# A change to a kernel

A Trainium2 kernel in Tile for eight cores. Each change is traced through the code before it is run; then its result is given, and at the end why.

## The inputs

From the reference program:

~~~python
D_MODEL = 1024
BATCH = 1
SEQ = 1024
DEPTH = 1
HEAD_DIM = 64
RWKV_HEADS = 8
RWKV_WIDTH = RWKV_HEADS * HEAD_DIM
ATT_HEADS = 8
ATT_WIDTH = ATT_HEADS * HEAD_DIM
IDX_HEADS = 8
IDX_DIM = 64
DECAY_RANK = 64
AAA_RANK = 64
GATE_RANK = 128
MAX_TOPK = 256
Q_BLOCK = 128
ROPE_THETA = 10000.0
D_FF = ((8 * D_MODEL // 3 + 255) // 256) * 256
NORM_EPS = 1e-6
LNX_EPS = 64e-5
RWKV_COLS = 3 * RWKV_WIDTH + DECAY_RANK + AAA_RANK + GATE_RANK
ATT_COLS = 3 * ATT_WIDTH
IDX_COLS = IDX_HEADS * IDX_DIM + IDX_DIM + IDX_HEADS
GATE_COLS = 2 * D_MODEL
IN_COLS = RWKV_COLS + ATT_COLS + IDX_COLS + GATE_COLS
kernel_name = "hybrid_rwkv7_dsa_gated_block"
_drawn_inputs = setup_float32
def setup_float32(seed: int = 0) -> dict:
    key = jax.random.key(0)
    ks = jax.random.split(key, 24)
    nrm = lambda k, shape, s: jax.random.normal(k, shape, jnp.float32) * s
    return {
        "x": jax.random.normal(ks[0], (BATCH, SEQ, D_MODEL), jnp.float32),
        "norm1_g": 1.0 + nrm(ks[1], (D_MODEL,), 0.05),
        "w_in": nrm(ks[2], (D_MODEL, IN_COLS), D_MODEL ** -0.5),
        "tshift_mu": jax.random.uniform(ks[3], (RWKV_COLS,), jnp.float32),
        "w_decay_up": nrm(ks[4], (DECAY_RANK, RWKV_WIDTH), 0.5 * DECAY_RANK ** -0.5),
        "w0": nrm(ks[5], (RWKV_WIDTH,), 0.5),
        "a_up": nrm(ks[6], (AAA_RANK, RWKV_WIDTH), 0.5 * AAA_RANK ** -0.5),
        "a0": nrm(ks[7], (RWKV_WIDTH,), 0.5),
        "g_up": nrm(ks[8], (GATE_RANK, RWKV_WIDTH), GATE_RANK ** -0.5),
        "k_k": 0.85 + nrm(ks[9], (RWKV_WIDTH,), 0.05),
        "k_a": 1.0 + nrm(ks[10], (RWKV_WIDTH,), 0.05),
        "r_k": nrm(ks[11], (RWKV_HEADS, HEAD_DIM), 0.1),
        "lnx_g": 1.0 + nrm(ks[12], (RWKV_WIDTH,), 0.05),
        "lnx_b": nrm(ks[13], (RWKV_WIDTH,), 0.01),
        "w_o_rwkv": nrm(ks[14], (RWKV_WIDTH, D_MODEL), RWKV_WIDTH ** -0.5),
        "w_o_att": nrm(ks[15], (ATT_WIDTH, D_MODEL), ATT_WIDTH ** -0.5),
        "w_out": nrm(ks[16], (D_MODEL, D_MODEL), D_MODEL ** -0.5),
        "norm2_g": 1.0 + nrm(ks[17], (D_MODEL,), 0.05),
        "w_ffn_in": nrm(ks[18], (D_MODEL, 2 * D_FF), D_MODEL ** -0.5),
        "w_ffn_out": nrm(ks[19], (D_FF, D_MODEL), D_FF ** -0.5),
        "normf_g": 1.0 + nrm(ks[20], (D_MODEL,), 0.05),
    }
def setup_float32(seed=0):
    import zlib
    import numpy as np
    out = dict(_drawn_inputs(seed))
    spreads = {}
    factors = {'w_decay_up': 2.862, 'k_k': 50.771, 'k_a': 2.728, 'lnx_g': 3.531, 'lnx_b': 25.071}
    for name, (base, spread) in spreads.items():
        noise = np.random.default_rng([zlib.crc32(name.encode()), seed]).standard_normal(out[name].shape)
        drawn = base * np.exp(spread * noise) if base else spread * noise
        out[name] = __import__('jax').numpy.asarray(drawn.astype(out[name].dtype))
    for name, factor in factors.items():
        out[name] = (out[name] * factor).astype(out[name].dtype)
    return out
def setup_inputs():
    return {k: jnp.asarray(v).astype(jnp.bfloat16) for k, v in setup_float32(0).items()}
~~~

## The kernel

This version passes the check below. Parts that the changes do not touch are left out, as marked.

~~~python
import numpy as np
import ml_dtypes
from concourse import mybir
import concourse.bass as bass
from concourse.kernels.custom_comms import mesh
BF = mybir.dt.bfloat16
F32 = mybir.dt.float32
AF = mybir.ActivationFunctionType
OP = mybir.AluOpType
AX = mybir.AxisListType
_ALL = ("core_a", "core_b", "hbm")
_GROUPS = [list(range(8))]
NEG = -1e30
TOPK = 256
N_BISECT = 12
NCHUNK = 8
NFI0 = 4
OFF_A = 1
C_DECAY = float(np.exp(-0.5))
def input_shard_spec():
    return {
        "w_decay_up": (None, _ALL),
# ... lines 23 to 32 left out
def _bf(a):
    return np.ascontiguousarray(np.asarray(a, np.float32).astype(ml_dtypes.bfloat16))
def _tables():
# ... lines 36 to 65 left out
    tie = np.stack([-(key // 256) * 256 * 2.0 ** -100, -(key % 256) * 2.0 ** -100])
    flag = np.where(np.arange(1024) < TOPK, -1e29, 0.0).astype(np.float32)
    rown = np.concatenate([cs * 0.125, flag[:, None]], axis=1).astype(np.float32)
    small = np.tile(np.concatenate([np.arange(1, 9), 2.0 ** -np.arange(N_BISECT + 1)]).astype(np.float32)[None, :], (128, 1))
    return _bf(cbf), _bf(ropek), _bf(cb), _bf(tie), rown, small
def kernel(tc, ins, outs):
    nc = tc.nc
    V, S, G, T = nc.vector, nc.scalar, nc.gpsimd, nc.tensor
    out = outs[0]
    SYNC = mybir.DependencyInfo(mybir.DependencyClass.Sync, mybir.DependencyReason.DATA)
# ... lines 76 to 85 left out
    with ExitStack() as es:
# ... lines 87 to 93 left out
        NB = {"a": 3, "b": 4, "c": 1}
        def psf(t="a"):
            return pp.tile([128, 512], F32, name="psf", tag=t, bufs=NB[t])
        def psh(t="a"):
            return pp.tile([128, 1024], BF, name="psh", tag=t, bufs=NB[t])
        def sbp(which):
            def f(shape, dt, name, tag=None, bufs=None):
                return pools[which].tile(shape, dt, name=name, tag=tag or name, **({} if bufs is None else {"bufs": bufs}))
            return f
        sb = sbp("b")
        def cst(shape, dt, name, tag=None):
            return cp.tile(shape, dt, name=name, tag=tag or name)
# ... lines 106 to 125 left out
        def bigdma(out, in_):
            i = dma(out=out, in_=in_)
            if len(big) >= 2:
                tc.add_manual_dep(i.ins, big[-2].ins.name, SYNC, reason="pace")
            big.append(i)
            return i
        def wchunk():
            return wst.tile([128, 8, 512], BF, name="wch", tag="w")
        def wcols(c0):
            t = wchunk()
            src = w_in[:, c0:c0 + 512].rearrange("(k p) n -> p k n", p=128)
            for i in range(2):
                bigdma(t[:, 4 * i:4 * i + 4, :], src[:, 4 * i:4 * i + 4, :])
            return t
# ... lines 140 to 193 left out
        def load_fi(i, t=None):
            t = t if t is not None else wchunk()
            for u in range(2):
                bigdma(t[:, :, 256 * u:256 * (u + 1)],
                       ins["w_ffn_in"][:, 2816 * u + 256 * i:2816 * u + 256 * (i + 1)].rearrange("(k p) n -> p k n", p=128))
            w_fi.append(t)
# ... lines 200 to 215 left out
        def pow_rsqrt(dst, src):
            n = src.shape[1]
            G.tensor_tensor(dst, src, nh[:, 0:n], OP.pow)
        def mean_rstd(src, name):
            ssq = cst([128, 2], F32, name + "s")
            jk = sb([128, 1024], BF, "junk")
            S.activation(jk[:, 0:512], src[:, 0:512], AF.Square, accum_out=ssq[:, 0:1])
            S.activation(jk[:, 512:1024], src[:, 512:1024], AF.Square, accum_out=ssq[:, 1:2])
            ms = cst([128, 1], F32, name + "m")
            V.scalar_tensor_tensor(ms[:], ssq[:, 0:1], 1.0, ssq[:, 1:2], OP.mult, OP.add)
            V.tensor_scalar(ms[:], ms[:], 1.0 / 1024, 1e-6, OP.mult, OP.add)
            rs = cst([128, 1], F32, name + "r")
            pow_rsqrt(rs[:], ms[:])
            return rs
        def gather(dst, src, pattern="R p f -> S p R f", kind="repeat"):
            with tc.collective(replica_groups=_GROUPS, shared_outs=[dst], sems=1) as cc:
                (recv,) = cc.sems
                inc = cc.remote_dma_broadcast_einops(dst, src, remote_sem=recv, **{kind: pattern})
                cc.wait_inc(recv, inc, acquire=[dst])
        ssq = [cst([128, 1], F32, "ssq%d" % i) for i in range(9)]
        rs_ = [cst([128, 1], F32, "rs%d" % i) for i in range(9)]
        def norm_rows(x, i):
            jk = sa([128, 1024], BF, "junk", tag=("thwd", "shw")[i % 2])
            if i in (4,):
                V.scalar_tensor_tensor(jk[:], x, 1.0, x, OP.mult, OP.mult, accum_out=ssq[i][:])
            else:
                S.activation(jk[:], x, AF.Square, accum_out=ssq[i][:])
            V.tensor_scalar(ssq[i][:], ssq[i][:], 1.0 / 1024, 1e-6, OP.mult, OP.add)
            pow_rsqrt(rs_[i][:], ssq[i][:])
# ... lines 245 to 317 left out
        def own_proj(w, width=512):
            p = psf("b")
            for k in range(8):
                T.matmul(p[:, 0:width], uo[:, k, :], w[:, k, 0:width], start=(k == 0), stop=(k == 7))
            return p
        cosq = rown[:, 0:32].unsqueeze(1).to_broadcast([128, 8, 32])
        sinq = rown[:, 32:64].unsqueeze(1).to_broadcast([128, 8, 32])
        def rope_q(p, name, tag=None):
            v4_ = p[:].rearrange("p (h two d) -> p h two d", h=8, two=2)
            x1, x2 = v4_[:, :, 0, :], v4_[:, :, 1, :]
            r = sb([128, 8, 2, 32], BF, name, tag)
            t = [sb([128, 8, 32], BF, "rpq%d" % i, tag="sr%d" % i) for i in range(4)]
            V.tensor_tensor(t[0][:], x1, cosq, OP.mult)
            V.tensor_tensor(t[1][:], x2, sinq, OP.mult)
            V.tensor_tensor(t[2][:], x1, sinq, OP.mult)
            V.tensor_tensor(t[3][:], x2, cosq, OP.mult)
            V.tensor_tensor(r[:, :, 0, :], t[0][:], t[1][:], OP.subtract)
            V.tensor_tensor(r[:, :, 1, :], t[2][:], t[3][:], OP.add)
            return r
        def head_t(src, name):
            dst = sb([64, 8, 128], BF, name)
            p = psh("b")
            for h in range(8):
                T.transpose(p[0:64, h * 128:(h + 1) * 128], src[:, h, :, :].rearrange("p a b -> p (a b)"), ident)
            S.copy(dst[:].rearrange("p h t -> p (h t)"), p[0:64, :])
            return dst
        def gen_rwkv():
# ... lines 345 to 362 left out
            def shift(g, dst):
                t1 = sb([128, 8, 128], BF, "t1w", tag="t1w%d" % g)
                src = pg[:, :, g, :]
                muc = pc[:, 6 + g:7 + g]
                V.tensor_scalar(t1[:], src, om[:, 6 + g:7 + g], None, OP.mult)
                V.scalar_tensor_tensor(dst[:, :, 1:128], src[:, :, 0:127], muc, t1[:, :, 1:128], OP.mult, OP.add)
                V.scalar_tensor_tensor(dst[:, 1:8, 0:1], src[:, 0:7, 127:128], muc, t1[:, 1:8, 0:1], OP.mult, OP.add)
                V.tensor_copy(dst[:, 0, 0:1], t1[:, 0, 0:1])
# ... lines 371 to 441 left out
            AR = sb([128, 4, 2, 128], BF, "AR")
            v4 = lambda t: t[:].rearrange("p (n t) -> p n t", n=4)
            be = sb([128, 512], BF, "be")
# ... lines 445 to 454 left out
            XT = sb([128, 8, 128], BF, "XT")
            Tm = [sb([128, 8, 128], BF, "Tm%d" % i) for i in range(2)]
            TT = [sb([128, 8, 128], BF, "TT%d" % i) for i in range(2)]
# ... lines 458 to 460 left out
            def hs(n):
                return slice(64 * (n // 4), 64 * (n // 4) + 64)
            def cs(n):
                return slice((n % 4) * 128, (n % 4 + 1) * 128)
# ... lines 465 to 484 left out
            def amask(l):
                for g in range(2):
                    gs = slice(4 * g, 4 * g + 4)
                    (G if l > 1 else V).tensor_tensor(AmT[l][:, gs, :], XT[:, gs, :], b4(lev[l]), OP.mult)
            for l in range(1, 4):
                amask(l)
            GR = sb([128, 8, 384], BF, "GR")
# ... lines 492 to 503 left out
            for l in range(1, 6):
                am = AmT[l]
                nxt = 1 - cur
                Q = [sb([128, 4, 128], BF, "Qs%d" % g, bufs=2) for g in range(2)]
# ... lines 508 to 543 left out
            VT = sb([128, 4, 128], BF, "VT", tag="exPe")
            BST = sb([128, 4, 128], BF, "BST", tag="exPi")
            KST = sb([128, 4, 128], BF, "KST", tag="qm")
            RHS = sb([128, 8, 2, 64], BF, "RHS", tag="mk1")
# ... lines 548 to 561 left out
            def vt(n):
                return VT[:, n % 4, 64 * (n // 4):64 * (n // 4) + 64]
# ... lines 564 to 577 left out
            yield
            gl = sb([128, 8, 64], BF, "gl", tag="exPs")
            V.tensor_tensor(gl[:], pgt[:].rearrange("p (n c) -> p n c", n=8), lng[:, 0:1, :].to_broadcast([128, 8, 64]), OP.mult)
            yield
            gs_ = sb([128, 8, 64], BF, "gs_", tag="be")
            S.copy(gs_[:].rearrange("p n c -> p (n c)"), pgt[:])
            pbn = psf()
            for n4 in range(4):
                T.matmul(pbn[:, 2 * n4:2 * n4 + 2], rkm[:, n4 * 128:(n4 + 1) * 128], rkc[:], start=True, stop=True)
            yield
            bon = sb([128, 8], F32, "bon")
            V.tensor_copy(bon[:], pbn[:, 0:8])
            h2 = sb([128, 8, 64], BF, "h2", tag="ka")
            for h in range(2):
                G.tensor_tensor(h2[:, 4 * h:4 * h + 4, :], VT[:, :, 64 * h:64 * h + 64],
                                bon[:].rearrange("p (n h) -> p n h", h=2)[:, :, h].unsqueeze(2).to_broadcast([128, 4, 64]), OP.mult)
            G.tensor_tensor(h2[:], h2[:], lng[:, 1:2, :].to_broadcast([128, 8, 64]), OP.add)
            G.tensor_tensor(h2[:], h2[:], gs_[:], OP.mult)
            yield
            WU = sb([128, 8, 128], BF, "WU", tag="shw")
            for g in range(2):
                p = psf()
                for i in range(4):
                    n = 4 * g + i
                    T.matmul(p[:, i * 128:(i + 1) * 128], TTf[:, n, :], RHS[:, n].rearrange("p a b -> p (a b)"), start=True, stop=True)
                (S.copy if g else V.tensor_copy)(WU[:, 4 * g:4 * g + 4, :].rearrange("p a b -> p (a b)"), p[:])
            MT = sb([64, 16, 64], BF, "MT", tag="thwd")
            NN = [sb([64, 8, 64], BF, "NN%d" % g, tag="Tm%d" % g) for g in range(2)]
            RT = sb([64, 8, 128], BF, "RT", tag="t1w0")
            YL = sb([128, 8, 64], F32, "YL", tag="sgd")
            for g in range(2):
                hb = slice(64 * g, 64 * g + 64)
                for e in range(2):
                    pmn = psf()
                    eb = slice(64 * e, 64 * e + 64)
                    for i in range(4):
                        n = 4 * g + i
                        c8 = 2 * i + e
                        cm = slice(i * 64, (i + 1) * 64)
                        cn = slice(256 + i * 64, 320 + i * 64)
                        T.matmul(pmn[0:64, cm], WU[eb, n, 0:64], BST[eb, i, hb], start=True, stop=False)
                        T.matmul(pmn[0:64, cm], idsel[g], dpc[:, c8, :], start=False, stop=True)
                        T.matmul(pmn[0:64, cn], BST[eb, i, hb], WU[eb, n, 64:128], start=True, stop=False)
                        T.matmul(pmn[0:64, cn], KST[eb, i, hb], VT[eb, i, hb], start=False, stop=True)
                    mtv = MT[:].rearrange("p (n e) c -> p n e c", e=2)[:, 4 * g:4 * g + 4, e, :]
                    nnv = NN[g][:].rearrange("p (n e) c -> p n e c", e=2)[:, :, e, :]
                    S.copy(mtv, pmn[0:64, 0:256].rearrange("p (n c) -> p n c", n=4))
                    V.tensor_copy(nnv, pmn[0:64, 256:512].rearrange("p (n c) -> p n c", n=4))
            St = sb([64, 16, 64], BF, "St", tag="t1w1")
            V.memset(St[:, 0, :], 0.0)
            V.tensor_copy(St[:, 1, :], NN[0][:, 0, :])
            for c in range(1, 15):
                p = psf()
                T.matmul(p[0:64, 0:64], ident[0:64, 0:64], NN[c // 8][:, c % 8, :], start=True, stop=False)
                T.matmul(p[0:64, 0:64], MT[:, c, :], St[:, c, :], start=False, stop=True)
                S.copy(St[:, c + 1, :], p[0:64, 0:64])
            for g in range(2):
                prt = psf()
                for i in range(4):
                    n = 4 * g + i
                    cc = slice(i * 128, (i + 1) * 128)
                    T.matmul(prt[0:64, cc], WU[:, n, 0:64], GR[:, n, 0:128], start=True, stop=False)
                    T.matmul(prt[0:64, cc], idsel[g], AR[:, i, 1, :], start=False, stop=True)
                S.copy(RT[:, 4 * g:4 * g + 4, :].rearrange("p a b -> p (a b)"), prt[0:64, :])
            pyl = psf()
            for n in range(8):
                cc = slice(n * 64, (n + 1) * 64)
                T.matmul(pyl[:, cc], GR[:, n, 0:128], WU[:, n, 64:128], start=True, stop=False)
                T.matmul(pyl[:, cc], GR[:, n, 256:384], vt(n), start=False, stop=True)
            S.copy(YL[:].rearrange("p n c -> p (n c)"), pyl[:])
            ysend = sb([128, 8, 64], BF, "ysend", tag="rkv0")
            for g in range(2):
                gs = slice(4 * g, 4 * g + 4)
                py = psf()
                for i in range(4):
                    n = 4 * g + i
                    for e in range(2):
                        T.matmul(py[64 * e:64 * e + 64, i * 64:(i + 1) * 64], RT[:, n, 64 * e:64 * e + 64], St[:, 2 * n + e, :],
                                 start=True, stop=True)
                yv = sb([128, 4, 64], F32, "yv", tag="t1r", bufs=2)
                V.tensor_tensor(yv[:], py[:, 0:256].rearrange("p (n c) -> p n c", n=4), YL[:, gs, :], OP.add)
                ysq = sb([128, 4, 64], F32, "ysq", tag="Qs0", bufs=2)
                S.activation(ysq[:], yv[:], AF.Square)
                sm = sb([128, 4], F32, "sm", bufs=2)
                V.tensor_reduce(sm[:], yv[:], AX.X, OP.add)
                mean = sb([128, 4], F32, "mean", bufs=2)
                V.tensor_scalar(mean[:], sm[:], 1.0 / 64, None, OP.mult)
                m2 = sb([128, 4], F32, "m2", bufs=2)
                V.tensor_tensor(m2[:], mean[:], mean[:], OP.mult)
                sqs = sb([128, 4], F32, "sqs", bufs=2)
                V.tensor_reduce(sqs[:], ysq[:], AX.X, OP.add)
                var = sb([128, 4], F32, "var", bufs=2)
                V.scalar_tensor_tensor(var[:], sqs[:], 1.0 / 64, m2[:], OP.mult, OP.subtract)
                V.tensor_scalar(var[:], var[:], 0.0, 64e-5, OP.max, OP.add)
                rstd = sb([128, 4], F32, "rstd", bufs=2)
                pow_rsqrt(rstd[:], var[:])
                yc = sb([128, 4, 64], F32, "yc", tag="Qs1", bufs=2)
                V.tensor_tensor(yc[:], yv[:], mean[:].unsqueeze(2).to_broadcast([128, 4, 64]), OP.subtract)
                V.tensor_tensor(yc[:], yc[:], gl[:, gs, :], OP.mult)
                V.tensor_tensor(yc[:], yc[:], rstd[:].unsqueeze(2).to_broadcast([128, 4, 64]), OP.mult)
                V.tensor_tensor(ysend[:, gs, :], yc[:], h2[:, gs, :], OP.add)
            gather(yrecv[:], ysend[:], "R P S F -> S P R F", "rearrange")
        st = {}
        def gen_kv():
            sb = sbp("b")
            kvs = sb([128, 8, 64], BF, "kvs", tag="kvs")
            vsend = sb([128, 8, 64], BF, "vsend")
            for n4 in range(2):
                p = psf("b")
                for i in range(4):
                    for k in range(8):
                        T.matmul(p[:, i * 128:(i + 1) * 128], uT[:, 4 * n4 + i, k, :], wkv[:, k, :], start=(k == 0), stop=(k == 7))
                yield
                pv = p[:].rearrange("p (i c) -> p i c", i=4)
                S.copy(kvs[:, 4 * n4:4 * n4 + 4, :], pv[:, :, 0:64])
                S.copy(vsend[:, 4 * n4:4 * n4 + 4, :], pv[:, :, 64:128])
            kvr = sb([128, 8, 2, 32], BF, "kvr")
            kv5 = kvs[:].rearrange("p n (two d) -> p n two d", two=2)
            cosk, sink = ropek[:, :, 0:32], ropek[:, :, 32:64]
            tk4 = sb([128, 4, 8, 32], BF, "tk4", tag="ge")
            tk = [tk4[:, i] for i in range(4)]
            V.tensor_tensor(tk[0], kv5[:, :, 0, :], cosk, OP.mult)
            V.tensor_tensor(tk[1], kv5[:, :, 1, :], sink, OP.mult)
            V.tensor_tensor(tk[2], kv5[:, :, 0, :], sink, OP.mult)
            V.tensor_tensor(tk[3], kv5[:, :, 1, :], cosk, OP.mult)
            V.tensor_tensor(kvr[:, :, 0, :], tk[0], tk[1], OP.subtract)
            V.tensor_tensor(kvr[:, :, 1, :], tk[2], tk[3], OP.add)
            kT = head_t(kvr, "kT")
            karr = cst([64, 8, 1024], BF, "karr", tag="uT")
            gather(karr[:], kT[:].rearrange("p n t -> p (n t)"))
            varr = cst([128, 8, 512], BF, "varr", tag="wer")
            gather(varr[:], vsend[:].rearrange("p n t -> p (n t)"))
            yield
            st["karr"], st["varr"] = karr, varr
            yield "kv"
            q_ = rope_q(own_proj(w_q), "qq", "qi")
            st["qT"] = head_t(q_, "qT")
            yield
        def gen_att():
            qi = rope_q(own_proj(w_qi), "qi")
            awx = cst([128, 8], F32, "awx")
            S.activation(awx[:], wix[:], AF.Abs)
            sgx = cst([128, 8], F32, "sgx")
            S.activation(sgx[:], wix[:], AF.Sign)
            qiT = sb([128, 4, 128], BF, "qiT", tag="pT0")
            p = psh("b")
            for j in range(4):
                T.transpose(p[:, j * 128:(j + 1) * 128], qi[:, 2 * j:2 * j + 2, :, :].rearrange("p h a b -> p (h a b)"), ident)
            S.copy(qiT[:].rearrange("p h t -> p (h t)"), p[:, 0:512])
            yield
            yield "qi"
            dsg = sb([128, 8, 128], BF, "dsg")
            for h in (0, 2, 3, 4, 6, 7):
                V.tensor_scalar(dsg[:, h, :], ident, sgx[:, h:h + 1], None, OP.mult)
            Bm2 = sb([128, 2], F32, "Bm2")
            sco = sb([128, 1024], F32, "sco")
            s16 = sb([128, 1024], BF, "s16")
            for hf in range(2):
                sc_ = psf("c")
                prevs = None
                for j in range(5):
                    new = []
                    if j < 4:
                        for e in range(2):
                            p = psf("b")
                            T.matmul(p[:].rearrange("p (r t) -> p r t", r=4), qiT[64 * e:64 * e + 64, j, :],
                                     pg[64 * e:64 * e + 64, 4 * hf:4 * hf + 4, 2, :], start=True, stop=True)
                            new.append(p)
                    for n_, (lw, sr) in enumerate(prevs or []):
                        T.matmul(sc_[:], lw, sr[:], start=(j == 1 and n_ == 0), stop=False)
                    prevs = []
                    for e, p in enumerate(new):
                        h = 2 * j + e
                        use_act = h not in (1, 5)
                        sr = sb([128, 512], BF, "sr", tag="sr%d" % (h % 4))
                        if use_act:
                            S.activation(sr[:], p[:], AF.Relu, scale=awx[:, h:h + 1])
                        else:
                            V.tensor_scalar(sr[:], p[:], 0.0, wix[:, h:h + 1], OP.max, OP.mult)
                        prevs.append((dsg[:, h, :] if use_act else ident, sr))
                    yield
                T.matmul(sc_[:], ones[0:2, :], tie[:, 512 * hf:512 * hf + 512], start=False, stop=True)
                V.tensor_reduce(Bm2[:, hf:hf + 1], sc_[:], AX.X, OP.max, apply_absolute_value=True)
                V.tensor_tensor(sco[:, 512 * hf:512 * hf + 512], sc_[:], cb[:, 512 * hf:512 * hf + 512], OP.add)
                S.copy(s16[:, 512 * hf:512 * hf + 512], sco[:, 512 * hf:512 * hf + 512])
                yield
            yield
            yield "sc"
            bmx = sb([128, 1], F32, "bmx")
            V.tensor_tensor(bmx[:], Bm2[:, 0:1], Bm2[:, 1:2], OP.max)
            V.tensor_scalar(bmx[:], bmx[:], 1.001, 1e-20, OP.mult, OP.add)
            wc = sb([128, N_BISECT + 1], F32, "wc")
            V.tensor_scalar(wc[:], small[:, 8:9 + N_BISECT], bmx[:], None, OP.mult)
            mid = sb([128, 1], F32, "mid", bufs=2)
            V.memset(mid[:], 0.0)
            gej = sb([128, 1024], BF, "gej", tag="ge")
            for i in range(N_BISECT):
                cnt = sb([128, 1], F32, "cnt", bufs=2)
                V.tensor_scalar(gej[:], s16[:], mid[:], None, OP.is_ge, OP.add, accum_out=cnt[:])
                sg = sb([128, 1], F32, "sg", bufs=2)
                V.tensor_scalar(sg[:], cnt[:], float(TOPK), -0.5, OP.is_ge, OP.add)
                md2 = sb([128, 1], F32, "mid", bufs=2)
                V.scalar_tensor_tensor(md2[:], sg[:], wc[:, i:i + 1], mid[:], OP.mult, OP.add)
                mid = md2
                if i % 2:
                    yield
            lo = sb([128, 1], F32, "lo")
            V.tensor_tensor(lo[:], mid[:], wc[:, N_BISECT:N_BISECT + 1], OP.subtract)
            hi = sb([128, 1], F32, "hi")
            V.tensor_tensor(hi[:], mid[:], wc[:, N_BISECT:N_BISECT + 1], OP.add)
            chi = sb([128, 1], F32, "chi")
            geb = sb([128, 1024], BF, "geb", tag="pT0")
            ge = sb([128, 1024], F32, "ge")
            V.tensor_scalar(geb[:], s16[:], hi[:], None, OP.is_ge, OP.add, accum_out=chi[:])
            V.scalar_tensor_tensor(ge[:], geb[:], NEG, sco[:], OP.mult, OP.add)
            m8 = sb([128, 8], F32, "m8")
            V.max(m8[:], ge[:])
            rr = sb([128, 1], F32, "rr")
            V.tensor_scalar(rr[:], chi[:], -1.0, float(TOPK), OP.mult, OP.add)
            oh = sb([128, 8], F32, "oh")
            hit = sb([128, 1], F32, "hit")
            V.tensor_scalar(oh[:], small[:, 0:8], rr[:], None, OP.is_equal, OP.add, accum_out=hit[:])
            oh2 = sb([128, 8], F32, "oh2")
            thr = sb([128, 1], F32, "thr")
            V.scalar_tensor_tensor(oh2[:], oh[:], 1.0, m8[:], OP.mult, OP.mult, accum_out=thr[:])
            V.tensor_scalar(hit[:], hit[:], -1.0, 1.0, OP.mult, OP.add)
            V.scalar_tensor_tensor(thr[:], hit[:], lo[:], thr[:], OP.mult, OP.add)
            V.tensor_tensor(thr[:], thr[:], rown[:, 64:65], OP.add)
            mb = sb([128, 1024], BF, "mb", tag="kT")
            V.tensor_scalar(mb[:], sco[:], thr[:], NEG, OP.is_lt, OP.mult)
            yield "topk"
            karr, varr, qT = st["karr"], st["varr"], st["qT"]
            rsum = sb([128, 8, 2], F32, "rsum")
            pes, pTs, pss_ = {}, {}, {}
            def att_s(h):
                pS = [psf("b"), psf("b")]
                nm = sb([128, 2], F32, "nm", bufs=3)
                for hf in range(2):
                    cc = slice(512 * hf, 512 * hf + 512)
                    T.matmul(pS[hf][:], qT[:, h, :], karr[:, h, cc], start=True, stop=False)
                    T.matmul(pS[hf][:], ident, mb[:, cc], start=False, stop=True)
                    V.tensor_reduce(nm[:, hf:hf + 1], pS[hf][:], AX.X, OP.max, negate=True)
                nmx = sb([128, 1], F32, "nmx", bufs=3)
                V.tensor_tensor(nmx[:], nm[:, 0:1], nm[:, 1:2], OP.min)
                pe = sb([128, 1024], BF, "pe", tag=("ge", "sco")[h % 2])
                for hf in range(2):
                    S.activation(pe[:, 512 * hf:512 * hf + 512], pS[hf][:], AF.Exp, bias=nmx[:], accum_out=rsum[:, h, hf:hf + 1])
                pes[h] = pe
            def att_t(h):
                ptp = psh("a" if done["A"] else "c")
                pe = pes.pop(h)
                for n in range(8):
                    T.transpose(ptp[:, n * 128:(n + 1) * 128], pe[:, n * 128:(n + 1) * 128], ident)
                pT = sb([128, 8, 128], BF, "pT", tag=("pT0", "dsg")[h % 2])
                pTv = pT[:].rearrange("p n t -> p (n t)")
                if h % 2:
                    V.tensor_copy(pTv[:], ptp[:])
                else:
                    V.tensor_copy(pTv[:, 0:512], ptp[:, 0:512])
                    S.copy(pTv[:, 512:1024], ptp[:, 512:1024])
                pTs[h] = pT
            def att_v(h):
                po = psf("a" if done["A"] else "c")
                pT = pTs.pop(h)
                for n in range(8):
                    T.matmul(po[:, 0:64], pT[:, n, :], varr[:, h, n * 64:(n + 1) * 64], start=(n == 0), stop=(n == 7))
                rv = sb([128, 1], F32, "rv", bufs=2)
                V.tensor_tensor(rv[:], rsum[:, h, 0:1], rsum[:, h, 1:2], OP.add)
                V.reciprocal(rv[:], rv[:])
                V.tensor_scalar(yb[:, h, :], po[:, 0:64], rv[:], None, OP.mult)
            for i in range(10):
                if i < 8:
                    att_s(i)
                    yield
                if 1 <= i < 9:
                    att_t(i - 1)
                    yield
                if i >= 2:
                    att_v(i - 2)
                    yield
        def gen_gate():
            for i in range(4):
                p = own_proj(w_g[i])
                yield
                S.activation(thg[:, 512 * i:512 * (i + 1)], p[:], AF.Tanh, scale=0.5)
        yrecv = cst([128, 8, 64], BF, "yrecv")
        thg = cst([128, 2048], BF, "thg")
        yb = cst([128, 8, 64], BF, "yb")
        alive = {}
        def upto(g, mark):
            while True:
                r = next(g, "end")
                if r == "end":
                    alive[g] = False
                if r in (mark, "end"):
                    return
        def step(g, n=1):
            r = None
            for _ in range(n):
                r = next(g, "end")
                if r == "end":
                    alive[g] = False
                    break
            return r
        done = {"A": False}
        gA, gB, gG = gen_rwkv(), gen_att(), gen_gate()
        gK = gen_kv()
        w_fo = []
        wfo_d = ins["w_ffn_out"].rearrange("(k p) n -> p k n", p=128)
        def fo_load(j):
            nk = 4 if j < 5 else 2
            for u in range(2):
                bigdma(w_fo[j][:, u * nk // 2:(u + 1) * nk // 2, :], wfo_d[:, 4 * j + u * nk // 2:4 * j + (u + 1) * nk // 2, :])
        def a_done():
            done["A"] = True
            wa_es.close()
            lp = es.enter_context(tc.sbuf_pool(name="late", bufs=1, side="right", reuse_waits="tile"))
            pools["a"] = lp
            sa = sbp("a")
            for j in range(2):
                load_fi(NFI0 + j, sa([128, 8, 512], BF, "wfx%d" % j))
            for i in range(6):
                w_fo.append(sa([128, 4 if i < 5 else 2, 1024], BF, "wfo%d" % i))
            fo_load(0)
            fo_load(1)
        def run_a(n):
            if not done["A"]:
                with tc.high_priority(offset=OFF_A):
                    step(gA, n)
                if not alive.get(gA, True):
                    a_done()
        upto(gB, "qi")
        upto(gA, "proj")
        with tc.high_priority(offset=200):
            upto(gB, "sc")
        upto(gK, "kv")
        r = None
        while r != "topk":
            with tc.high_priority(offset=300):
                r = step(gB)
            run_a(2)
        step(gK, 9)
        n = 0
        while alive.get(gB, True) or not done["A"]:
            run_a(2)
            if n % 3 == 0:
                step(gG)
            if alive.get(gB, True):
                step(gB)
            n += 1
        step(gG, 100)
        wb_es.close()
        lq = es.enter_context(tc.sbuf_pool(name="lateb", bufs=1, reuse_waits="tile"))
        pools["b"] = lq
        g2b = sb([128, 1024], BF, "g2b")
        dma(out=g2b[:], in_=ins["norm2_g"][:].partition_broadcast(128))
        for i in range(NFI0 + 2, 11):
            load_fi(i)
            if i - NFI0 < 6:
                fo_load(i - NFI0)
        for j in range(11 - NFI0, 6):
            fo_load(j)
        gfb = sb([128, 1024], BF, "gfb")
        dma(out=gfb[:], in_=ins["normf_g"][:].partition_broadcast(128))
        yT = sb([128, 2, 4, 128], BF, "yT")
        mg = [sb([128, 1024], F32, "mg%d" % j) for j in range(2)]
        for j, src, wv in ((0, yrecv, vor), (1, yb, voa)):
            p = psh()
            for k in range(4):
                T.transpose(p[:, k * 128:(k + 1) * 128], src[:, 2 * k:2 * k + 2, :].rearrange("p a b -> p (a b)"), ident)
            V.tensor_copy(yT[:, j].rearrange("p k t -> p (k t)"), p[:, 0:512])
            for hf in range(2):
                cc = slice(512 * hf, 512 * hf + 512)
                p2 = psf()
                for k in range(4):
                    T.matmul(p2[:], yT[:, j, k, :], wv[:, k, cc], start=(k == 0), stop=(k == 3))
                V.scalar_tensor_tensor(mg[j][:, cc], thg[:, 1024 * j + 512 * hf:1024 * j + 512 * hf + 512], 1.0, p2[:], OP.add, OP.mult)
        mer = sb([128, 1024], BF, "mer")
        for hf in range(2):
            cc = slice(512 * hf, 512 * hf + 512)
            V.tensor_tensor(mer[:, cc], mg[0][:, cc], mg[1][:, cc], OP.add)
        def transpose_rows(src, name, scale=1.0):
            dst = sb([128, 8, 128], BF, name)
            for hf in range(2):
                p = psh()
                for k in range(4):
                    T.transpose(p[:, k * 128:(k + 1) * 128], src[:, (4 * hf + k) * 128:(4 * hf + k + 1) * 128], ident)
                d = dst[:, 4 * hf:4 * hf + 4, :].rearrange("p k t -> p (k t)")
                if hf == 0:
                    V.tensor_scalar(d, p[:, 0:512], scale, None, OP.mult)
                else:
                    S.activation(d, p[:, 0:512], AF.Copy, scale=scale)
            return dst
        mT = transpose_rows(mer, "mT", 0.5)
        h1 = sb([128, 1024], F32, "h1", tag="mg1")
        for hf in range(2):
            cc = slice(512 * hf, 512 * hf + 512)
            p = psf()
            for k in range(8):
                T.matmul(p[:], mT[:, k, :], w_out[hf][:, k, :], start=(k == 0), stop=(k == 7))
            V.tensor_tensor(h1[:, cc], p[:], xo[:, cc], OP.add)
        def rms(src, gb, name, tag):
            rs = mean_rstd(src, name)
            o = sb([128, 1024], BF, name, tag)
            for hf in range(2):
                cc = slice(512 * hf, 512 * hf + 512)
                V.scalar_tensor_tensor(o[:, cc], src[:, cc], rs[:], gb[:, cc], OP.mult, OP.mult)
            return o
# ... lines 986 to 1012 left out
~~~

## The check

Each version is built for the chip and then run in the instruction-level simulator with its race detector on. The run must end, and the outputs must be finite and agree with the reference within bounds. A version can fail by a data race, a semaphore race, a deadlock, NaN or inf, wrong values, a read of memory that it has not written, or a refusal by the build. The simulator fills memory that was never written with NaN and refuses most reads of bytes that still belong to an earlier tile. Tile gives a tile its slot at its first write; tiles of one tag take their slots in the order in which the code first writes them, while other ready work may be reordered; a deadlock over slots is found when the kernel is built.

## Change 1, to the kernel above

~~~diff
--- before.py
+++ after.py
@@ -775,9 +775,9 @@
                 cnt = sb([128, 1], F32, "cnt", bufs=2)
                 V.tensor_scalar(gej[:], s16[:], mid[:], None, OP.is_ge, OP.add, accum_out=cnt[:])
                 sg = sb([128, 1], F32, "sg", bufs=2)
-                V.tensor_scalar(sg[:], cnt[:], float(TOPK), -0.5, OP.is_ge, OP.add)
+                G.tensor_scalar(sg[:], cnt[:], float(TOPK), -0.5, OP.is_ge, OP.add)
                 md2 = sb([128, 1], F32, "mid", bufs=2)
-                V.scalar_tensor_tensor(md2[:], sg[:], wc[:, i:i + 1], mid[:], OP.mult, OP.add)
+                G.scalar_tensor_tensor(md2[:], sg[:], wc[:, i:i + 1], mid[:], OP.mult, OP.add)
                 mid = md2
                 if i % 2:
                     yield
~~~

### Trace

1. The diff has one hunk, inside the bisection loop of `gen_att`. Two instructions move from `V` to `G`: the `tensor_scalar` writing `sg` from `cnt`, and the `scalar_tensor_tensor` writing `md2` from `sg`, `wc[:, i:i + 1]` and `mid`. Tags touched are `cnt`, `sg` and `mid`, each `[128, 1]` F32 with `bufs=2`, and `wc` `[128, 13]` F32. Shapes, indices, tags and the order of statements stay.

2. Operand memory. `cnt`, `sg`, `wc`, `mid` and `md2` all come from `sb`, which is `sbp("b")`. The tiles of PSUM come from `pp.tile` through `psf` and `psh`, and none of the five is made there. The rule that GpSimd cannot access PSUM is therefore not touched.

3. Is `tensor_scalar` with `is_ge` then `add` legal on GpSimd? The printed lines already run `G.tensor_tensor` with `OP.pow`, `OP.mult` and `OP.add`, which shows elementwise ALU work there. No printed `G.tensor_scalar` exists. The Trainium skill's GPSIMD page lists no ban on two-op scalar forms, and it does not say which comparison ops its kernels have. The immediates are 256.0 and -0.5, both plain fp32. This stays a small open point on the builder.

4. Is `G.scalar_tensor_tensor` legal? It takes `sg` as tensor, `wc[:, i:i + 1]` as per-partition scalar and `mid` as second tensor, all fp32 in SBUF. All printed `scalar_tensor_tensor` calls go to `V`. The Trainium skill does not say whether the Pool engine holds this opcode; it names `tensor_tensor`, `iota`, `memset` and `tensor_copy` for it. This is the greater doubt of the two, for a build refusal, with no printed line that proves or closes it.

5. Values, first trip i=0: `mid` is 0 from `V.memset`, `cnt` counts `s16 >= 0`. If `cnt` is 300, `is_ge` gives 1, plus -0.5 is 0.5; `md2 = 0.5 * wc[:, 0] + 0`, with `wc[:, 0]` equal to `bmx`. If `cnt` is 100, `sg` is -0.5. The same arithmetic holds on either engine: counts up to 1024 are exact in fp32, and 0.5 times a value is exact. Only the final add rounds, once, in fp32. Middle trip i=6 uses `wc[:, 6]`, last trip i=11 uses `wc[:, 11]`; the column of `N_BISECT` = 12 goes to `lo` and `hi` on `V`, within 13 columns.

6. Does the cross-engine chain lose an order? Each trip is V (`gej`, `cnt`), then G (`sg`), then G (`md2`), then V again with `mid[:]` as its scalar. Tile records read-after-write on each tile and emits the semaphores. The `accum_out` write of `cnt` is an operand of the instruction and is tracked likewise; before the change it also had a consumer on `V`, and `pow_rsqrt` shows `V` to `G` handoffs on `[P, n]` data.

7. Between the two `G` instructions, does core k read another core's partitions? The Trainium skill says consecutive Pool instructions are no barrier between Q7 cores, and a hazard arises when one reads partitions a different core wrote. Here core k writes `sg` on partitions 16k to 16k+15 and reads the same ones. Tile's dependency covers the pair in addition.

8. Slots. `mid` has two: the memset tile in slot 0, trip 0 `md2` in slot 1, trip 1 `md2` in slot 0. The trip 1 write needs the memset tile released; its last readers are trip 0's V count and trip 0's G update, both earlier in the chain. At i=11 the write goes to slot 0, whose prior tile was last read at trip 10. `cnt` and `sg` turn over the same way: trip 2's `cnt` waits on trip 0's `G` read, which precedes trip 1 in the chain. No cycle forms, since each wait points backwards.

9. Can the `G` queue block? Its other work includes `pow_rsqrt`, `h2`, the `amask` products and collectives. `run_a(2)` runs `gen_rwkv` alongside this loop, so both streams share `G`. If `G` holds an instruction waiting on `V`, `V` must not wait on a later `G` instruction in reverse; both queues come from one scheduled order in which dependencies precede their users, so such a loop has no printed source. The shared port with DVE is a lock held per instruction, which delays and does not deadlock.

10. After the loop, `lo` and `hi` read the final `mid` on `V`; that tile is the G write of i=11, a tracked dependency. `gej` and `s16` access is unchanged.

11. Weighing: order, slots and arithmetic all close. What stays open is whether the builder takes `scalar_tensor_tensor` with a pointer scalar on GpSimd; no printed line refuses it. The riskiest new access is V's read of `mid[:]` written by `G`, closed by `md2` being an ordinary tracked tile. The forecast is a pass, with a build refusal as the main alternative.

Verdict before the run: it passes the check (chance of passing: 77 in 100).

### Result

The version was refused by the build.

~~~text
ValueError: I-785: Engine Pool is invalid for TensorScalarPtr instruction. Must be DVE. A scalar_tensor_tensor runs only on the Vector engine (DVE), and the compiler refuses the program. Use nc.vector.scalar_tensor_tensor
~~~

## Trying a fix

Step 4 raised this doubt: the refused Pool TensorScalarPtr is the line `G.scalar_tensor_tensor(md2[:], ...)`, a form for DVE only. The repair must form `sg * wc + mid` on `G`; two `G.tensor_tensor` calls do so, with `OP.mult` and `OP.add` as in the `h2` lines.

~~~diff
--- before.py
+++ after.py
@@ -778,5 +778,6 @@
                 G.tensor_scalar(sg[:], cnt[:], float(TOPK), -0.5, OP.is_ge, OP.add)
                 md2 = sb([128, 1], F32, "mid", bufs=2)
-                G.scalar_tensor_tensor(md2[:], sg[:], wc[:, i:i + 1], mid[:], OP.mult, OP.add)
+                G.tensor_tensor(sg[:], sg[:], wc[:, i:i + 1], OP.mult)
+                G.tensor_tensor(md2[:], sg[:], mid[:], OP.add)
                 mid = md2
                 if i % 2:
~~~

No `scalar_tensor_tensor` remains on `G`. Since `sg` is 0.5 or -0.5, its product with `wc` is exact and only the add rounds, as before. The 12 trips gain 12 Pool instructions and no tile or space; every access stays on its own partitions. The remaining risk is that the build refuses `G.tensor_scalar` with `OP.is_ge`, which the first refusal may have hidden. A pass is more likely. Chance of passing: 85 in 100.

The patched version passed the check.

The run confirms that the build accepts both `G.tensor_tensor` calls and the kept `G.tensor_scalar` with `OP.is_ge`, and that the values stay within bounds; the patched version was not run on a chip. The patch cures the fault and adds no more order than the update needs. Both moved steps stay on `G`; what it gives up is the single fused instruction, now two, with `sg` overwritten in place.

## Why change 1 failed

The deciding rule comes from the build's message: a `scalar_tensor_tensor` runs only on the Vector engine, so the compiler refuses the program whatever the shapes, values or memory of its operands. Before the change the update of `md2` was issued on `V`, as is every other printed `scalar_tensor_tensor`. The other moved line, the `G.tensor_scalar` that writes `sg`, stands unchanged in the patched version, so it is not the cause.

On a chip. The build refuses this version, so no program exists and nothing reaches a chip.

The trace in hindsight. Step 4 found the right place and left it open: it noted that "All printed `scalar_tensor_tensor` calls go to `V`". Step 11 then turned "no printed line refuses it" into a forecast of a pass, reading the lack of a stated ban as permission.

The printed code gave a hint, though no proof: before the change, the printed elementwise work on `G` is only `tensor_tensor`, in `pow_rsqrt`, `amask` and `h2`, while every printed `scalar_tensor_tensor`, those on SBUF operands included, is on `V`.

Step 8 holds: the memset `mid` tile has two readers, trip 0's count and trip 0's update. Step 3's doubt about `G.tensor_scalar` with `OP.is_ge` and two immediates is closed by the patched version, which keeps that line and passes.

To carry over. When a change moves an instruction from the Vector engine to Pool, check each opcode by name for that engine: `scalar_tensor_tensor` is refused there, while `tensor_scalar` with two immediates and `tensor_tensor` on `[128, 1]` operands were accepted.
